# A change to a kernel

A Trainium2 kernel in Tile. Each change is traced through the code before it is run; then its result is given, and at the end why.

## The inputs

From the reference program:

~~~python
D_MODEL = 1024
BATCH = 1
SEQ = 256
DEPTH = 2
GRID_W = 64
CTX_LEN = 256
LN_EPS = 1e-5
HEAD_DIM = 64
N_HEADS_A = D_MODEL // (2 * HEAD_DIM)
V_DIM = 2 * HEAD_DIM
QK_W = N_HEADS_A * 2 * HEAD_DIM
V_W = N_HEADS_A * V_DIM
ATTN_OUT = V_W
ATTN_SCALE = HEAD_DIM ** -0.5
Q_BLOCK = 128
ROPE_BASE = 10000.0
ROPE_AXIS_PAIRS = HEAD_DIM // 4
CHUNK = 128
SGU_GROUPS = 4
SGU_W = D_MODEL // 2
SGU_GC = SGU_W // SGU_GROUPS
AB_IN = 2 * QK_W + V_W + 2 * SGU_W
AB_OUT = ATTN_OUT + SGU_W
AB_SPLITS = [QK_W, 2 * QK_W, 2 * QK_W + V_W, 2 * QK_W + V_W + SGU_W]
POOL_WINDOWS = (2, 4, 8, 16)
N_POOL_GROUPS = len(POOL_WINDOWS)
POOL_W = D_MODEL
POOL_GC = POOL_W // N_POOL_GROUPS
P_HEADS = 8
N_KEYS = 128
N_EXPERTS = N_KEYS * N_KEYS
P_TOPK = 16
D_KEY = 256
D_KEY_HALF = D_KEY // 2
PEER_BLOCK = 128
kernel_name = 'hybrid_diffattn_sgu_pool_peer_trunk'
_drawn_inputs = setup_inputs
def setup_inputs(seed: int = 0) -> dict:
    key = jax.random.key(seed)
    ks = jax.random.split(key, 24)
    n_even = (DEPTH + 1) // 2
    n_odd = DEPTH // 2
    beta = (8.0 * DEPTH) ** -0.25
    def nrm(k, shape, s):
        return jax.random.normal(k, shape, jnp.float32) * s
    return {
        'x': nrm(ks[0], (BATCH, SEQ, D_MODEL), 1.0),
        'c': nrm(ks[1], (BATCH, D_MODEL), 1.0),
        'ctx': nrm(ks[2], (BATCH, CTX_LEN, D_MODEL), 1.0),
        'c_ctx': nrm(ks[3], (D_MODEL,), 1.0),
        'ada_w': nrm(ks[4], (DEPTH, D_MODEL, 6 * D_MODEL), 0.5 * D_MODEL ** -0.5),
        'ada_b': nrm(ks[5], (DEPTH, 6 * D_MODEL), 0.02),
        'ln_g': 1.0 + nrm(ks[6], (DEPTH, 2, D_MODEL), 0.05),
        'ln_b': nrm(ks[7], (DEPTH, 2, D_MODEL), 0.02),
        'ab_w_in': nrm(ks[8], (n_even, D_MODEL, AB_IN), D_MODEL ** -0.5),
        'ab_w_out': nrm(ks[9], (n_even, AB_OUT, D_MODEL), beta * AB_OUT ** -0.5),
        'diff_lam': nrm(ks[10], (n_even, 4, HEAD_DIM), 0.1),
        'diff_norm_g': 1.0 + nrm(ks[11], (n_even, V_DIM), 0.05),
        'sgu_ln_g': 1.0 + nrm(ks[12], (n_even, SGU_W), 0.05),
        'sgu_ln_b': nrm(ks[13], (n_even, SGU_W), 0.02),
        'sgu_w': nrm(ks[14], (n_even, SGU_GROUPS, CHUNK, CHUNK), CHUNK ** -0.5),
        'sgu_b': 1.0 + nrm(ks[15], (n_even, SGU_GROUPS, CHUNK), 0.1),
        'pool_w_in': nrm(ks[16], (n_odd, D_MODEL, POOL_W), D_MODEL ** -0.5),
        'pool_w_grp': nrm(ks[17], (n_odd, N_POOL_GROUPS, POOL_GC, POOL_GC), POOL_GC ** -0.5),
        'pool_scale': 1.0 + nrm(ks[18], (n_odd, POOL_W), 0.1),
        'pool_w_out': nrm(ks[19], (n_odd, POOL_W, D_MODEL), beta * POOL_W ** -0.5),
        'peer_wq': nrm(ks[20], (DEPTH, D_MODEL, P_HEADS * D_KEY), D_MODEL ** -0.5),
        'peer_keys': nrm(ks[21], (DEPTH, P_HEADS, 2, N_KEYS, D_KEY_HALF), D_KEY_HALF ** -0.5),
        'peer_u': nrm(ks[22], (DEPTH, N_EXPERTS, D_MODEL), D_MODEL ** -0.5),
        'peer_v': nrm(ks[23], (DEPTH, N_EXPERTS, D_MODEL), beta),
    }
def setup_inputs(seed=0):
    import zlib
    import numpy as np
    out = dict(_drawn_inputs(seed))
    spreads = {}
    factors = {'ada_b': 2.857,
     'diff_lam': 5.657,
     'diff_norm_g': 7.875,
     'sgu_ln_g': 25.37,
     'sgu_ln_b': 48.688,
     'sgu_b': 7.365,
     'pool_scale': 5.159}
    for name, (base, spread) in spreads.items():
        noise = np.random.default_rng([zlib.crc32(name.encode()), seed]).standard_normal(out[name].shape)
        drawn = base * np.exp(spread * noise) if base else spread * noise
        out[name] = __import__('jax').numpy.asarray(drawn.astype(out[name].dtype))
    for name, factor in factors.items():
        out[name] = (out[name] * factor).astype(out[name].dtype)
    return out
~~~

## The kernel

This version passes the check below. Parts that the changes do not touch are left out, as marked.

~~~python
import math
from collections import deque
from contextlib import ExitStack
import numpy as np
import concourse.bass as bass
import concourse.tile as tile
from concourse import mybir
from concourse.masks import make_identity
FT = mybir.dt.float32
FR = mybir.dt.float32r
BF = mybir.dt.bfloat16
I32 = mybir.dt.int32
U32 = mybir.dt.uint32
AF = mybir.ActivationFunctionType
OP = mybir.AluOpType
AX = mybir.AxisListType
PSUM = bass.MemoryType.PSUM
D = 1024
S = 256
NK = 128
ALPHA = 4.0 ** 0.25
EPS = 1e-5
LAM_INIT = 0.8 - 0.6 * math.exp(0.0)
WINDOWS = (2, 4, 8, 16)
class Build:
    def __init__(self, tc, a, out):
# ... lines 27 to 33 stand in the diff
        self.items.append(dict(src=None, run=fn))
    def load(self, it):
        it["raw"] = self.stream.tile([128, 1024], FT, name="raw", bufs=4)
        self.nc.sync.dma_start(it["raw"], it["src"])
    def split(self, it):
# ... lines 39 to 42 left out
        lo = self.stream.tile([128, 1024], FR, name="lo", bufs=3)
        nc.scalar.activation(hi, it["raw"], AF.Copy)
        eng = nc.vector if it["lo"] == "v" else nc.gpsimd
        eng.tensor_sub(lo, it["raw"], hi.bitcast(FT))
        it["hi"], it["lo_t"] = hi, lo
    def work(self, budget):
        while self.bg and budget > 0:
# ... lines 50 to 58 stand in the diff
            it["n"] = n
        state = dict(loaded=0, cut=0)
        def ahead(n):
            while state["cut"] < min(n + 3, len(ws)):
                while state["loaded"] < min(state["cut"] + 4, len(ws)):
# ... lines 64 to 67 left out
        for it in self.items:
            if it["src"] is None:
                it["run"]()
                continue
            ahead(it["n"])
            if it["split"]:
# ... lines 74 to 84 stand in the diff
        mm(out, s[0], m[1], start=False, stop=False)
        mm(out, s[1], m[0], start=False, stop=stop)
    def parts(self, hi, lo, src):
        self.nc.scalar.activation(hi, src, AF.Copy)
        self.nc.vector.tensor_sub(lo, src, hi.bitcast(FT))
    def pt(self):
        return self.psum.tile([128, 512], FT, name="pt", bufs=4)
    def pa(self):
        return self.psum.tile([128, 512], FT, name="pa", bufs=4)
    def rsqrt(self, x, w):
# ... lines 95 to 106 stand in the diff
        w = src.shape[-1]
        st = p.tile([128, 2, 6], FT, name="ln_st", bufs=2)
        mv = p.tile([128, 2], FT, name="ln_mv", bufs=2)
        n = w // 512
        for j in range(n):
            nc.vector.bn_stats(st[:, j], src[:, 512 * j:512 * j + 512])
        nc.vector.bn_aggr(mv, st[:, :n])
        ve = p.tile([128, 1], FT, name="ln_ve", bufs=2)
        nc.vector.tensor_scalar(ve, mv[:, 1:2], EPS, None, op0=OP.add)
        rs = self.rsqrt(ve, 1)
        nc.vector.tensor_scalar(dst, src, mv[:, 0:1], rs, op0=OP.subtract, op1=OP.mult)
    def htiles(self):
        hi = [self.hpool.tile([128, 4, 256], FR, name="h", bufs=4) for _ in range(2)]
        lo = [self.hpool.tile([128, 4, 256], FR, name="h", bufs=4) for _ in range(2)]
# ... lines 121 to 123 left out
    def to_hT(self, pool, xh, sc, bi):
# ... lines 125 to 127 left out
        for nb in range(2):
            s = slice(128 * nb, 128 * nb + 128)
            for q in range(2):
# ... lines 131 to 134 left out
                for k in range(4):
                    kk = 4 * q + k
                    if k % 2:
                        nc.vector.tensor_scalar(full[q][:, k, s], p[:, 128 * k:128 * k + 128], sc[:, kk:kk + 1],
                                                bi[:, kk:kk + 1], op0=OP.mult, op1=OP.add)
                    else:
# ... lines 141 to 162 stand in the diff
        s = self.const.tile([128, 8], FT, name=f"hs{l}{m}")
        t = self.const.tile([128, 8], FT, name=f"hb{l}{m}")
        nc.vector.scalar_tensor_tensor(s, sc, 1.0, g, op0=OP.add, op1=OP.mult)
# ... lines 166 to 172 stand in the diff
                if i == 0:
                    acc[:] = [self.pa() for _ in range(4)]
                for nb in range(2):
                    s = stat(k, nb)
# ... lines 177 to 189 stand in the diff
            elif k == 1:
                st["sum"] = pool.tile([128, 1024], FT, name="aacc", bufs=1)
                nc.gpsimd.tensor_tensor(st["sum"], w, st["acc"], op=OP.add)
                st["acc"] = st["sum"]
            else:
                nc.gpsimd.tensor_tensor(st["acc"], w, st["acc"], op=OP.add)
        def end():
            acc = st["acc"]
            if kind == "col":
                p = self.pt()
                for k in range(8):
# ... lines 201 to 215 stand in the diff
            es.enter_context(tc.manual_schedule())
            self.const = es.enter_context(tc.tile_pool(name="const", bufs=1))
            self.small = es.enter_context(tc.tile_pool(name="small", bufs=1))
            self.hpool = es.enter_context(tc.tile_pool(name="hpool", bufs=1))
            self.stream = es.enter_context(tc.tile_pool(name="stream", bufs=1))
            self.psum = es.enter_context(tc.tile_pool(name="psum", bufs=1, space=PSUM))
            dram = es.enter_context(tc.tile_pool(name="dram", bufs=1, space=bass.MemoryType.DRAM))
            c = self.const
            self.ident = c.tile([128, 128], FT, name="ident")
            make_identity(nc, self.ident)
            self.ones = c.tile([128, 1], FT, name="ones")
# ... lines 227 to 254 left out
    def first(self, es):
        nc, tc, a = self.nc, self.tc, self.a
        st = {}
        px, pg, pt_, pl = ExitStack(), ExitStack(), ExitStack(), ExitStack()
        acc = []
        def start():
            P = st["P"] = px.enter_context(tc.tile_pool(name="first", bufs=1))
            G = st["G"] = pg.enter_context(tc.tile_pool(name="gate", bufs=1))
            st["hc"] = [P.tile([128, 4, 256], FR, name=f"hc{q}") for q in range(4)]
            st["rope"] = P.tile([128, 2, 256], FT, name="rope")
            nc.scalar.dma_start(st["rope"], a["rope"])
            st["perm"] = P.tile([128, 128], FT, name="perm")
# ... lines 267 to 292 left out
            st["cat"] = [P.tile([128, 12, 256], FR, name=f"cat{i}") for i in range(2)]
            st["uT"] = G.tile([128, 4, 256], FT, name="uT")
# ... lines 295 to 304 left out
                        row = st["G"].tile([2, 1024], FT, name="adrow", bufs=1)
# ... lines 306 to 315 left out
        for q in range(4):
            def run(raw, q=q):
# ... lines 318 to 327 left out
                self.parts(hi, lo, x)
                if q == 3:
                    P = st["P"]
# ... lines 331 to 339 stand in the diff
            for j, k in enumerate(ks):
                cs = slice(w * j, w * j + w)
# ... lines 342 to 350 left out
        for t in range(4):
            def run(hi, lo, t=t):
# ... lines 353 to 376 left out
            t = st["G"].tile([128, 4, 128], FT, name="sgt", bufs=2)
            nc.vector.tensor_add(t, p.rearrange("p (g c) -> p g c", g=4), st["sgu_b"].rearrange("p (g c) -> p g c", g=4))
            nc.vector.tensor_mul(t, t, st["uT"][:, :, s])
            self.parts(st["cat"][0][:, 8:12, s], st["cat"][1][:, 8:12, s], t)
        for t in range(4):
            def run(hi, lo, t=t):
                if t % 2 == 0:
                    st["gu"] = self.pa()
                transposed(hi, lo, [(st["gu"][:, 256 * (t % 2):256 * (t % 2) + 256], self.h)])
                if t % 2:
                    nc.scalar.activation(st["uT"][:, t - 1:t + 1], st["gu"].rearrange("p (a b) -> p a b", a=2), AF.Gelu_apprx_tanh)
            def after(t=t):
                ada_step()
                if t == 3:
                    for nb in range(2):
                        spatial(nb)
                    pg.close()
                    T = st["T"] = pt_.enter_context(tc.tile_pool(name="attn", bufs=1))
            self.item(w[n], run, after=after)
# ... lines 396 to 410 stand in the diff
            mx = T.tile([128, 2, 4], FT, name="amx", bufs=3)
            e = []
            q, k = st["q", g], st["k", g]
            for m in range(2):
                ms = slice(64 * m, 64 * m + 64)
# ... lines 416 to 427 left out
        def turn(g, h, nb):
            T = st["T"]
            if nb == 0:
                st["aT", g, h] = [T.tile([128, 4, 256], FR, name=f"aT{i}", bufs=2) for i in range(2)]
            e = st.pop(("e", g, h, nb))
            p = self.pt()
            for b in range(4):
                nc.tensor.transpose(p[:, 128 * b:128 * b + 128], e[:, 128 * b:128 * b + 128], self.ident)
            s = slice(128 * nb, 128 * nb + 128)
            aT = st["aT", g, h]
            self.parts(aT[0][:, :, s], aT[1][:, :, s], p.rearrange("p (a b) -> p a b", a=4))
        def mix(g, h):
            T = st["T"]
            aT = st.pop(("aT", g, h))
            v = st["v", g]
            if h == 0:
                st["sq"] = T.tile([128, 2, 256], FT, name="sq", bufs=2)
                st["og"] = T.tile([128, 2, 256], FT, name="og", bufs=2)
            p = self.pt()
            hs = slice(128 * h, 128 * h + 128)
            for b in range(4):
                self.mm3(p[:, :256], (v[0][:, b, hs], v[1][:, b, hs]), (aT[0][:, b], aT[1][:, b]), b == 0, b == 3)
            nc.scalar.activation(st["sq"][:, h], p[:, :256], AF.Square)
            nc.scalar.activation(st["og"][:, h], p[:, :256], AF.Copy, scale=st["ng8"])
# ... lines 452 to 479 stand in the diff
                    p = self.pa()
                    transposed(hi, lo, [(p[:, :256], self.h), (p[:, 256:], hc)])
                    st["p"] = p
                def after(g=g, t=t):
                    if t == 0:
                        T = st["T"]
# ... lines 486 to 496 stand in the diff
                    st["p"] = self.pa()
                    transposed(hi, lo, [(st["p"][:, :256], self.h)])
# ... lines 499 to 505 stand in the diff
                    if t == 0:
                        st["pv"] = [self.pa() for _ in range(4)]
                    f = [lambda k: self.h(k, slice(0, 128)), lambda k: self.h(k, slice(128, 256)),
                         lambda k: hc(k, slice(0, 128)), lambda k: hc(k, slice(128, 256))]
                    natural(list(range(4 * t, 4 * t + 4)), 256, hi, lo, [(p[:, :256], x) for p, x in zip(st["pv"], f)])
                    if t == 1:
# ... lines 512 to 558 stand in the diff
        pA, pR, pG, pV = ExitStack(), ExitStack(), ExitStack(), ExitStack()
        acc = []
        def start():
            st["A"] = [pA.enter_context(tc.tile_pool(name="A0", bufs=1)).tile([128, 64, 256], FT, name="A0")]
            st["R"] = pR.enter_context(tc.tile_pool(name="route", bufs=1))
            G = st["G"] = pG.enter_context(tc.tile_pool(name="gmap", bufs=1, side="right"))
            R = st["R"]
            st["topv"] = R.tile([128, 2, 8, 2, 16], FT, name="topv")
            st["topi"] = R.tile([128, 2, 8, 2, 16], U32, name="topi")
            st["best"] = R.tile([128, 2, 8, 16], FT, name="best")
            st["pos"] = R.tile([128, 2, 8, 16], U32, name="pos")
# ... lines 570 to 577 stand in the diff
            for k in range(8):
                cs = slice(128 * k, 128 * k + 128)
# ... lines 580 to 582 left out
            for k in range(8):
                cs = slice(128 * k, 128 * k + 128)
# ... lines 585 to 597 stand in the diff
            for nb in range(2):
                s = slice(128 * nb, 128 * nb + 128)
# ... lines 600 to 618 stand in the diff
            v = st["topv"][:, nb, h]
            cd = st["R"].tile([128, 80], FT, name="cand", bufs=2)
            nc.vector.tensor_scalar(cd[:, 0:16], v[:, 1], v[:, 0, 0:1], None, op0=OP.add)
            nc.vector.tensor_tensor(cd[:, 16:72].rearrange("p (a b) -> p a b", b=8), v[:, 0, 1:8][:, :, None].to_broadcast([128, 7, 8]),
                                    v[:, 1, 0:8][:, None, :].to_broadcast([128, 7, 8]), op=OP.add)
            nc.vector.tensor_scalar(cd[:, 72:80], v[:, 0, 8:16], v[:, 1, 0:1], None, op0=OP.add)
            top16(st["best"][:, nb, h], st["pos"][:, nb, h], cd)
        def decode_a():
            R = st["R"]
            W = [128, 256]
            pos = st["pos"].rearrange("p a b c -> p (a b c)")
# ... lines 630 to 667 left out
        def turn():
            R = st["R"]
# ... lines 670 to 675 left out
            for nb in range(2):
                nc.tensor.transpose(p[:, 128 * nb:128 * nb + 128], st["best"][:, nb].rearrange("p a b -> p (a b)"), self.ident)
            g = R.tile([128, 256], FT, name="gt")
            nc.vector.tensor_copy(g, p[:, :256])
            for i in range(3):
# ... lines 681 to 688 stand in the diff
            def wide(x):
# ... lines 690 to 718 stand in the diff
                    st["p"] = self.pa()
                tile_mm(st["p"][:, 256 * (j % 2):256 * (j % 2) + 256], hi, lo)
            def after(j=j):
# ... lines 722 to 776 stand in the diff
            nc.scalar.dma_start(st["row"], self.growd[l][1].to_broadcast([128, 1024]))
            st["ada"] = deque()
            if l == 0:
                for j, kind in ((0, "col"), (1, "col"), (2, "row"), (3, "col"), (4, "col"), (5, "row")):
                    st["ada"].extend(self.ada(V, 1, j, kind, self.adac[:, 1, j] if kind == "col" else self.growd[1][j // 3]))
        self.hook(middle)
        def gate_tiles(g):
# ... lines 784 to 810 stand in the diff
    def second(self, es):
        nc, tc, a = self.nc, self.tc, self.a
        st = {}
        px = ExitStack()
        z, acc = [], []
        def start():
# ... lines 817 to 823 stand in the diff
            st["xs"] = P.tile([128, 2, 1024], FT, name="xs")
            rows = []
            for x in ("ln_g", "ln_b"):
                r = P.tile([128, 1024], FT, name=x)
                nc.scalar.dma_start(r, a[x][0, 1:2].to_broadcast([128, 1024]))
                rows.append(r)
            for nb in range(2):
                nc.gpsimd.tensor_tensor(st["xs"][:, nb], t[nb], rows[0], op=OP.mult)
                nc.gpsimd.tensor_tensor(st["xs"][:, nb], st["xs"][:, nb], rows[1], op=OP.add)
            st["grow"] = P.tile([128, 1024], FT, name="grow")
# ... lines 834 to 841 left out
        rows = [a["pool_w_in"][128 * k:128 * k + 128] for k in range(8)]
# ... lines 843 to 849 left out
        for nb in range(2):
# ... lines 851 to 866 left out
        for t in range(2):
            def run(hi, lo, t=t):
                for gg in range(2):
# ... lines 870 to 879 left out
                    self.parts(st["y"][0][:, 2 * g:2 * g + 2], st["y"][1][:, 2 * g:2 * g + 2], st["yf"][:, 2 * g:2 * g + 2])
            self.item(a["pool_w_grp"][t], run)
        rows = [a["pool_w_out"][128 * k:128 * k + 128] for k in range(8)]
        def stat(k, nb):
            s = slice(128 * nb, 128 * nb + 128)
# ... lines 885 to 908 stand in the diff
            for x in ("ln_g", "ln_b"):
                r = P.tile([128, 1024], FT, name=x)
                nc.scalar.dma_start(r, a[x][1, 1:2].to_broadcast([128, 1024]))
                rows.append(r)
# ... lines 913 to 917 left out
def _constants():
    pos = np.arange(S)
# ... lines 920 to 922 left out
    rope = np.stack([np.concatenate([cos] * 4), np.concatenate([-sin, sin] * 2)], axis=1)
    perm = np.zeros((128, 128))
# ... lines 925 to 934 left out
    return dict(rope=rope.astype(f), perm=perm.astype(f), pool_m=np.ascontiguousarray(pm).astype(f))
def _layout(i):
# ... lines 937 to 955 left out
    a["diff_norm_g"] = g["diff_norm_g"].reshape(128, 1)
    a["sgu_ln_g"], a["sgu_ln_b"] = g["sgu_ln_g"], g["sgu_ln_b"]
    a["sgu_wT"] = g["sgu_w"][0].transpose(2, 0, 1).reshape(128, 512)
    a["sgu_b"] = g["sgu_b"].reshape(1, 512)
    a["pool_w_in"], a["pool_w_out"] = g["pool_w_in"][0], g["pool_w_out"][0]
# ... lines 961 to 967 stand in the diff
    return {k: c(v) for k, v in a.items()}
def program(nc, arrays):
    a = {}
    for k, v in arrays.items():
        a[k] = nc.dram_tensor("in_" + k, v.shape, mybir.dt.from_np(v.dtype), kind="ExternalInput").ap()
# ... lines 973 to 983 left out
~~~

## The check

Each version is built for the chip and then run in the instruction-level simulator with its race detector on. The run must end, and the outputs must be finite and agree with the reference within bounds. A version can fail by a data race, a semaphore race, a deadlock, NaN or inf, wrong values, a read of memory that it has not written, or a refusal by the build. The simulator fills memory that was never written with NaN and refuses most reads of bytes that still belong to an earlier tile. Tile gives a tile its slot at its first write; tiles of one tag take their slots in the order in which the code first writes them, while other ready work may be reordered; a deadlock over slots is found when the kernel is built.

## Change 1, to the kernel above

~~~diff
--- before.py
+++ after.py
@@ -27,7 +27,7 @@
         self.tc, self.nc, self.a, self.out = tc, tc.nc, a, out
         self.items = []
         self.bg = deque()
-        self.pos = 0
+        self.next = []
     def item(self, src, run, split=True, budget=2.0, lo="v", after=None):
         self.items.append(dict(src=src, run=run, split=split, budget=budget, lo=lo, after=after))
     def hook(self, fn):
@@ -50,9 +50,17 @@
             cost, fn = self.bg.popleft()
             fn()
             budget -= cost
+    def defer(self, fn):
+        self.next.append(fn)
+    def settle(self):
+        fns, self.next = self.next, []
+        for f in fns:
+            f()
     def drain(self):
-        while self.bg:
-            self.bg.popleft()[1]()
+        while self.bg or self.next:
+            if self.bg:
+                self.bg.popleft()[1]()
+            self.settle()
     def run_items(self):
         ws = [it for it in self.items if it["src"] is not None]
         for n, it in enumerate(ws):
@@ -74,11 +82,14 @@
                 it["run"](it["hi"], it["lo_t"])
             else:
                 it["run"](it["raw"])
+            self.settle()
             if it["after"]:
                 it["after"]()
             self.work(it["budget"])
             for k in ("raw", "hi", "lo_t", "run", "after"):
                 it.pop(k, None)
+    def lo_engine(self, t):
+        return "g" if t < 40 or t % 2 else "v"
     def mm3(self, out, s, m, start, stop):
         mm = self.nc.tensor.matmul
         mm(out, s[0], m[0], start=start, stop=False)
@@ -95,12 +106,17 @@
         nc, p = self.nc, self.small
         y = p.tile([128, 16], FT, name="rs_y", bufs=2)[:, :w]
         t = p.tile([128, 16], FT, name="rs_t", bufs=2)[:, :w]
+        r = p.tile([128, 16], FT, name="rs_r", bufs=2)[:, :w]
         nc.vector.tensor_scalar(y.bitcast(I32), x.bitcast(I32), -0.5, 1597463007.0, op0=OP.mult, op1=OP.add)
-        for _ in range(3):
-            nc.vector.tensor_mul(t, y, y)
-            nc.vector.tensor_mul(t, t, x)
-            nc.vector.tensor_scalar(t, t, -0.5, 1.5, op0=OP.mult, op1=OP.add)
-            nc.vector.tensor_mul(y, y, t)
+        nc.vector.tensor_mul(r, y, y)
+        nc.vector.tensor_mul(r, r, x)
+        nc.vector.tensor_scalar(t, r, 0.375, -1.25, op0=OP.mult, op1=OP.add)
+        nc.vector.tensor_mul(t, t, r)
+        nc.vector.scalar_tensor_tensor(y, t, 1.875, y, op0=OP.add, op1=OP.mult)
+        nc.vector.tensor_mul(r, y, y)
+        nc.vector.tensor_mul(r, r, x)
+        nc.vector.tensor_scalar(r, r, -0.5, 1.5, op0=OP.mult, op1=OP.add)
+        nc.vector.tensor_mul(y, y, r)
         return y
     def norm(self, dst, src):
         nc, p = self.nc, self.small
@@ -141,22 +157,22 @@
                         nc.scalar.activation(full[q][:, k, s], p[:, 128 * k:128 * k + 128], AF.Identity,
                                              scale=sc[:, kk:kk + 1], bias=bi[:, kk:kk + 1])
                 self.parts(self.hhi[q][:, :, s], self.hlo[q][:, :, s], full[q][:, :, s])
-    def resid_norm(self, pool, acc, res, alpha, grow):
-        nc = self.nc
-        xh = []
+    def resid_norm(self, acc, res, grow, ts, xs):
+        nc, p = self.nc, self.small
+        sm = p.tile([128, 2], FT, name="n_sm", bufs=2)
+        va = p.tile([128, 2], FT, name="n_va", bufs=2)
         for nb in range(2):
-            t = pool.tile([128, 1024], FT, name="rt", bufs=2)
+            t = ts[nb]
             for c in range(2):
                 s = slice(512 * c, 512 * c + 512)
                 nc.vector.tensor_mul(t[:, s], acc[2 * nb + c], grow[:, s])
-            if alpha is None:
-                nc.vector.tensor_add(t, t, res[:, nb])
-            else:
-                nc.vector.scalar_tensor_tensor(t, res[:, nb], alpha, t, op0=OP.mult, op1=OP.add)
-            x = pool.tile([128, 1024], FT, name="xh", bufs=2)
-            self.norm(x, t)
-            xh.append(x)
-        return xh
+            nc.vector.scalar_tensor_tensor(t, res[nb], ALPHA, t, op0=OP.mult, op1=OP.add, accum_out=sm[:, nb:nb + 1])
+            nc.vector.tensor_scalar(sm[:, nb:nb + 1], sm[:, nb:nb + 1], -1.0 / D, None, op0=OP.mult)
+            nc.scalar.activation(res[nb], t, AF.Square, bias=sm[:, nb:nb + 1], accum_out=va[:, nb:nb + 1])
+        nc.vector.tensor_scalar(va, va, 1.0 / D, EPS, op0=OP.mult, op1=OP.add)
+        rs = self.rsqrt(va, 2)
+        for nb in range(2):
+            nc.vector.tensor_scalar(xs[nb], ts[nb], sm[:, nb:nb + 1], rs[:, nb:nb + 1], op0=OP.add, op1=OP.mult)
     def hcols(self, l, m, sc, sh):
         nc = self.nc
         g, b = self.lngc[:, l, m], self.lnbc[:, l, m]
@@ -166,7 +182,7 @@
         nc.vector.scalar_tensor_tensor(t, sc, 1.0, b, op0=OP.add, op1=OP.mult)
         nc.vector.tensor_add(t, t, sh)
         return s, t
-    def rowsum_product(self, acc, w_rows, stat, lo="v", budget=2.0, order=None, name=""):
+    def rowsum_product(self, acc, w_rows, stat, lo="v", order=None, after=None):
         ks = order or list(range(len(w_rows)))
         for i, k in enumerate(ks):
             def run(hi, lo_t, i=i, k=k):
@@ -177,13 +193,15 @@
                     for c in range(2):
                         cs = slice(512 * c, 512 * c + 512)
                         self.mm3(acc[2 * nb + c], s, (hi[:, cs], lo_t[:, cs]), i == 0, i == len(ks) - 1)
-            self.item(w_rows[k], run, lo=lo, budget=budget)
+            self.item(w_rows[k], run, lo=lo, after=after)
     def ada(self, pool, l, j, kind, dst):
         nc = self.nc
         st = {}
+        def load(k):
+            w = st["w", k] = pool.tile([128, 1024], FT, name="aw", bufs=3)
+            nc.sync.dma_start(w, self.a["ada_w"][l, 128 * k:128 * k + 128, 1024 * j:1024 * j + 1024])
         def step(k):
-            w = pool.tile([128, 1024], FT, name="aw", bufs=3)
-            nc.sync.dma_start(w, self.a["ada_w"][l, 128 * k:128 * k + 128, 1024 * j:1024 * j + 1024])
+            w = st.pop(("w", k))
             nc.scalar.activation(w, w, AF.Copy, scale=self.csil[:, k, 0:1])
             if k == 0:
                 st["acc"] = w
@@ -201,15 +219,22 @@
                     nc.tensor.matmul(p[:, k:k + 1], acc[:, 128 * k:128 * k + 128], self.ones[:, 0:1], start=True, stop=True)
                 nc.vector.tensor_add(dst, p[:, :8], self.adabc[:, l, j])
             else:
-                w = pool.tile([128, 1024], FT, name="aw", bufs=3)
-                nc.sync.dma_start(w[0:1], self.a["ada_b"][l:l + 1, 1024 * j:1024 * j + 1024])
+                w = st["w", 8]
                 for c in range(2):
                     s = slice(512 * c, 512 * c + 512)
                     p = self.pt()
                     nc.tensor.matmul(p[0:1], self.ones[:, 0:1], acc[:, s], start=True, stop=True)
                     nc.vector.tensor_add(w[0:1, s], p[0:1], w[0:1, s])
-                nc.sync.dma_start(dst, w[0:1])
-        return [(0.05, lambda k=k: step(k)) for k in range(8)] + [(1.0, end)]
+                nc.scalar.dma_start(dst, w[0:1])
+        def go(i):
+            if i < 8:
+                load(i)
+            elif kind == "row":
+                w = st["w", 8] = pool.tile([128, 1024], FT, name="aw", bufs=3)
+                nc.sync.dma_start(w[0:1], self.a["ada_b"][l:l + 1, 1024 * j:1024 * j + 1024])
+            if i >= 1:
+                step(i - 1)
+        return [lambda i=i: go(i) for i in range(9)] + [None, None, end]
     def build(self):
         nc, tc, a = self.nc, self.tc, self.a
         with ExitStack() as es:
@@ -331,9 +356,11 @@
                     st["ada"] = deque(self.ada(P, 0, 2, "row", self.growd[0][0]) + self.ada(P, 0, 3, "col", self.adac[:, 0, 3])
                                       + self.ada(P, 0, 4, "col", self.adac[:, 0, 4]) + self.ada(P, 0, 5, "row", self.growd[0][1]))
             self.item(a["xT" if q < 2 else "cT"][q % 2], run, split=False)
-        def ada_step():
-            if st["ada"]:
-                st["ada"].popleft()[1]()
+        def ada_step(n=1):
+            for _ in range(n):
+                f = st["ada"] and st["ada"].popleft()
+                if f:
+                    f()
         def hc(k, s=slice(0, 256)):
             return st["hc"][k // 4][:, k % 4, s], st["hc"][2 + k // 4][:, k % 4, s]
         def natural(ks, w, hi, lo, outs):
@@ -396,15 +423,17 @@
             n += 1
         def rope(dst, h, p):
             T = st["T"]
-            raw = T.tile([128, 256], FT, name="rp", bufs=2)
+            raw = T.tile([128, 256], FT, name="rp", bufs=3)
             nc.scalar.activation(raw, p, AF.Copy)
-            pp = self.pt()
-            nc.tensor.matmul(pp[:, :256], st["perm"], raw, start=True, stop=True)
-            t = T.tile([128, 256], FT, name="rt1", bufs=2)
-            nc.vector.tensor_mul(t, pp[:, :256], st["rope"][:, 1])
-            nc.vector.tensor_mul(raw, raw, st["rope"][:, 0])
-            nc.vector.tensor_add(t, t, raw)
-            self.parts(dst[0][:, h, :256], dst[1][:, h, :256], t)
+            def rest():
+                pp = self.pt()
+                nc.tensor.matmul(pp[:, :256], st["perm"], raw, start=True, stop=True)
+                t = T.tile([128, 256], FT, name="rt1", bufs=2)
+                nc.gpsimd.tensor_tensor(raw, raw, st["rope"][:, 0], op=OP.mult)
+                nc.vector.tensor_mul(t, pp[:, :256], st["rope"][:, 1])
+                nc.vector.tensor_add(t, t, raw)
+                self.parts(dst[0][:, h, :256], dst[1][:, h, :256], t)
+            self.defer(rest)
         def scores(g, h, nb):
             T = st["T"]
             s = slice(128 * nb, 128 * nb + 128)
@@ -452,28 +481,39 @@
         def rms(g):
             T = st["T"]
             p = self.pt()
+            sq, o = st["sq"], st["og"]
             for h in range(2):
                 for nb in range(2):
-                    nc.tensor.matmul(p[:, 2 * h + nb:2 * h + nb + 1], st["sq"][:, h, 128 * nb:128 * nb + 128], self.ones,
+                    nc.tensor.matmul(p[:, 2 * h + nb:2 * h + nb + 1], sq[:, h, 128 * nb:128 * nb + 128], self.ones,
                                      start=True, stop=True)
             ms = T.tile([128, 4], FT, name="ms", bufs=2)
             nc.vector.tensor_scalar(ms, p[:, :4], 1.0 / 128, EPS, op0=OP.mult, op1=OP.add)
             rs = self.rsqrt(ms, 4)
-            p = self.pt()
-            for j in range(4):
-                nc.tensor.transpose(p[:, 128 * j:128 * j + 128], rs[:, j:j + 1].to_broadcast([128, 128]), self.ident)
-            o = st["og"]
-            nc.vector.tensor_mul(o, o, p.rearrange("p (a b) -> p a b", a=2))
-            self.parts(st["cat"][0][:, 2 * g:2 * g + 2], st["cat"][1][:, 2 * g:2 * g + 2], o)
-        def heads(g):
-            def sc(h, nb):
-                return 3.0, lambda: scores(g, h, nb)
-            def tu(h, nb):
-                return 0.8, lambda: turn(g, h, nb)
-            def mi(h):
-                return 0.2, lambda: mix(g, h)
-            return [sc(0, 0), sc(0, 1), tu(0, 0), sc(1, 0), tu(0, 1), sc(1, 1), mi(0), tu(1, 0), tu(1, 1), mi(1),
-                    (2.0, lambda: rms(g))]
+            def rest():
+                p = self.pt()
+                for j in range(4):
+                    nc.tensor.transpose(p[:, 128 * j:128 * j + 128], rs[:, j:j + 1].to_broadcast([128, 128]), self.ident)
+                nc.vector.tensor_mul(o, o, p.rearrange("p (a b) -> p a b", a=2))
+                self.parts(st["cat"][0][:, 2 * g:2 * g + 2], st["cat"][1][:, 2 * g:2 * g + 2], o)
+            self.defer(rest)
+        def unit(u):
+            if 2 <= u < 18:
+                g, r = divmod(u - 2, 4)
+                turn(g, r // 2, r % 2)
+            if u >= 4 and u % 2 == 0:
+                g, r = divmod(u - 4, 4)
+                mix(g, r // 2)
+            if u >= 7 and u % 4 == 3:
+                rms((u - 7) // 4)
+            if u < 16:
+                g, r = divmod(u, 4)
+                scores(g, r // 2, r % 2)
+        def units(n=1):
+            for _ in range(n):
+                if st["unit"] < 20:
+                    unit(st["unit"])
+                    st["unit"] += 1
+        st["unit"] = 0
         for g in range(4):
             for t in range(2):
                 def run(hi, lo, t=t):
@@ -486,11 +526,13 @@
                         st["k", g] = [T.tile([128, 2, 512], FR, name=f"kT{i}", bufs=2) for i in range(2)]
                         st["q", g] = [T.tile([128, 2, 256], FR, name=f"qT{i}", bufs=2) for i in range(2)]
                         st["v", g] = [T.tile([128, 4, 256], FR, name=f"v{i}", bufs=2) for i in range(2)]
-                    ada_step()
+                    ada_step(2)
                     k = st["k", g]
                     rope(k, t, st["p"][:, :256])
                     self.parts(k[0][:, t, 256:], k[1][:, t, 256:], st["p"][:, 256:])
-                self.item(w[n], run, after=after, budget=4.0)
+                    if g:
+                        units()
+                self.item(w[n], run, after=after)
                 n += 1
             for t in range(2):
                 def run(hi, lo):
@@ -499,7 +541,7 @@
                 def after(g=g, t=t):
                     ada_step()
                     rope(st["q", g], t, st["p"][:, :256])
-                self.item(w[n], run, after=after, budget=2.0)
+                self.item(w[n], run, after=after)
                 n += 1
             for t in range(2):
                 def run(hi, lo, t=t, g=g):
@@ -512,47 +554,47 @@
                         v = st["v", g]
                         for b in range(4):
                             self.parts(v[0][:, b], v[1][:, b], st["pv"][b][:, :256])
-                        self.bg.extend(heads(g))
-                self.item(w[n], run, after=ada_step, budget=4.0)
+                def after(g=g):
+                    ada_step()
+                    if g:
+                        units()
+                self.item(w[n], run, after=after)
                 n += 1
         def columns():
-            while st["ada"]:
-                st["ada"].popleft()[1]()
             st["hs"], st["hb"] = self.hcols(0, 0, self.adac[:, 0, 4], self.adac[:, 0, 3])
-        self.hook(columns)
+        st["cols"] = columns
         rows = [a["ab_w_out"][128 * k:128 * k + 128] for k in range(12)]
         def stat(k, nb):
-            if k == 6:
-                self.drain()
+            if k == 5 and nb == 0:
+                st["cols"]()
+            if k == 6 and nb == 0:
+                while st["unit"] < 20:
+                    units()
+                    self.settle()
             s = slice(128 * nb, 128 * nb + 128)
             return st["cat"][0][:, k, s], st["cat"][1][:, k, s]
-        self.rowsum_product(acc, rows, stat, order=[8, 9, 10, 11, 0, 1, 2, 3, 4, 5, 6, 7], budget=5.0)
+        self.rowsum_product(acc, rows, stat, order=[8, 9, 10, 11, 0, 1, 2, 3, 4, 5, 6, 7],
+                            after=lambda: (ada_step(), units()))
         def finish():
-            self.drain()
             pt_.close()
             L = pl.enter_context(tc.tile_pool(name="late", bufs=1))
-            res = L.tile([128, 2, 1024], FT, name="res")
-            nc.scalar.dma_start(res, a["x"].rearrange("(b p) d -> p b d", p=128))
+            res = [L.tile([128, 1024], FT, name=f"res{i}") for i in range(2)]
+            for nb in range(2):
+                nc.scalar.dma_start(res[nb], a["x"][128 * nb:128 * nb + 128])
             grow = L.tile([128, 1024], FT, name="grow")
             nc.scalar.dma_start(grow, self.growd[0][0].to_broadcast([128, 1024]))
-            xh = self.resid_norm(L, acc, res, ALPHA, grow)
-            self.to_hT(L, xh, st["hs"], st["hb"])
-            self.spill(L, xh, 0)
+            self.mixed(L, acc, res, grow, 0, st["hs"], st["hb"])
             pl.close()
             px.close()
         self.hook(finish)
-    def spill(self, L, xh, l):
-        nc, a = self.nc, self.a
-        rows = []
-        for x in ("ln_g", "ln_b"):
-            r = L.tile([128, 1024], FT, name="s" + x)
-            nc.scalar.dma_start(r, a[x][l, 0:1].to_broadcast([128, 1024]))
-            rows.append(r)
+    def mixed(self, L, acc, res, grow, l, hs, hb):
+        nc = self.nc
+        ts = [L.tile([128, 1024], FT, name=f"rt{i}") for i in range(2)]
+        xh = [L.tile([128, 1024], FT, name=f"xh{i}") for i in range(2)]
+        self.resid_norm(acc, res, grow, ts, xh)
+        self.to_hT(L, xh, hs, hb)
         for nb in range(2):
-            nc.gpsimd.tensor_tensor(xh[nb], xh[nb], rows[0], op=OP.mult)
-            nc.gpsimd.tensor_tensor(xh[nb], xh[nb], rows[1], op=OP.add)
-            nc.gpsimd.tensor_scalar(xh[nb], xh[nb], ALPHA, 0.0, op0=OP.mult, op1=OP.add)
-            nc.gpsimd.dma_start(self.xhd[l][nb], xh[nb])
+            nc.scalar.dma_start(self.xhd[l][nb], xh[nb])
     def peer(self, es, l):
         nc, tc, a = self.nc, self.tc, self.a
         st = {}
@@ -570,8 +612,7 @@
             st["i1d"] = G.tile([128, 256, 2], BF, name="i1d")
             st["i2d"] = G.tile([128, 256, 2], BF, name="i2d")
             st["gd"] = [G.tile([128, 256, 2], BF, name=f"gd{i}") for i in range(3)]
-            st["chunks"] = 0
-            st["done"] = 0
+            st.update(chunks=0, done=0, ch=0, hot=[], maps=[])
         self.hook(start)
         def tile_mm(out, hi, lo):
             mm = nc.tensor.matmul
@@ -585,13 +626,9 @@
                 mm(out, lo[:, cs], self.h(k)[0], start=False, stop=k == 7)
         def query(h, p):
             R = st["R"]
-            q = [R.tile([128, 2, 256], FR, name=f"q{i}", bufs=1) for i in range(2)]
+            q = [R.tile([128, 2, 256], FR, name=f"q{i}", bufs=2) for i in range(2)]
             self.parts(q[0], q[1], p.rearrange("p (a b) -> p a b", a=2))
-            kr = R.tile([128, 2, 128], FT, name="kr", bufs=1)
-            nc.scalar.dma_start(kr, a["keysT"][l, h])
-            ks = [R.tile([128, 2, 128], FR, name=f"ks{i}", bufs=1) for i in range(2)]
-            self.parts(ks[0], ks[1], kr)
-            st["q", h] = q, ks
+            st["q", h] = q, [x[:, h] for x in st["keys"]]
         def score(h):
             q, ks = st.pop(("q", h))
             p = self.pt()
@@ -600,19 +637,21 @@
                 for x in range(2):
                     c = 256 * nb + 128 * x
                     self.mm3(p[:, c:c + 128], (q[0][:, x, s], q[1][:, x, s]), (ks[0][:, x], ks[1][:, x]), True, True)
-            sc = st["R"].tile([128, 2, 2, 128], FT, name="sc", bufs=2)
+            sc = st["R"].tile([128, 2, 2, 128], FT, name="sc", bufs=9)
             nc.scalar.activation(sc, p.rearrange("p (a b c) -> p a b c", a=2, b=2), AF.Copy)
             st["s", h] = sc
+            for nb in range(2):
+                self.bg.append((1.3, lambda nb=nb: top(h, nb, 0)))
+                self.bg.append((1.3, lambda nb=nb: top(h, nb, 1)))
+                self.bg.append((1.1, lambda nb=nb: pairs(h, nb)))
         def top16(v, i, src):
             nc.vector.max(v[:, 0:8], src)
             nc.vector.max_index(i[:, 0:8], v[:, 0:8], src)
             nc.vector.match_replace(src, v[:, 0:8], src, -3.0e38)
             nc.vector.max(v[:, 8:16], src)
             nc.vector.max_index(i[:, 8:16], v[:, 8:16], src)
-        def top(h, nb):
-            sc = st["s", h]
-            for x in range(2):
-                top16(st["topv"][:, nb, h, x], st["topi"][:, nb, h, x], sc[:, nb, x])
+        def top(h, nb, x):
+            top16(st["topv"][:, nb, h, x], st["topi"][:, nb, h, x], st["s", h][:, nb, x])
         def pairs(h, nb):
             if nb:
                 st.pop(("s", h))
@@ -681,8 +720,8 @@
                 nc.vector.tensor_copy(st["gd"][i], g[:, :, None].to_broadcast([128, 256, 2]))
                 if i < 2:
                     nc.vector.tensor_sub(g, g, st["gd"][i][:, :, 0])
-        def gate_map(ch):
-            R, A = st["G"], st["A"]
+        def one_hots(ch):
+            G = st["G"]
             ns = slice(4 * ch, 4 * ch + 4)
             shape = [128, 4, 64, 2]
             io = self.iota.rearrange("p (a b) -> p a b", b=2)[:, None].to_broadcast(shape)
@@ -690,29 +729,42 @@
                 return x[:, ns][:, :, None, :].to_broadcast(shape)
             def v4(x):
                 return x.rearrange("p n (a b) -> p n a b", b=2)
-            e2 = R.tile([128, 4, 128], BF, name="e2", bufs=2)
-            e1 = R.tile([128, 4, 128], BF, name="e1", bufs=2)
+            e2 = G.tile([128, 4, 128], BF, name="e2", bufs=2)
+            e1 = G.tile([128, 4, 128], BF, name="e1", bufs=2)
             nc.vector.tensor_tensor(v4(e2), io, wide(st["i2d"]), op=OP.is_equal)
             nc.vector.tensor_tensor(v4(e1), io, wide(st["i1d"]), op=OP.is_equal)
             m = []
             for i in range(3):
-                x = R.tile([128, 4, 128], BF, name=f"m{i}", bufs=2)
+                x = G.tile([128, 4, 128], BF, name=f"m{i}", bufs=2)
                 nc.vector.tensor_tensor(v4(x), v4(e1), wide(st["gd"][i]), op=OP.mult)
                 m.append(x)
+            return ch, e2, m
+        def map_product(ch, e2, m):
             p = self.pt()
             for j in range(4):
                 for i in range(3):
                     nc.tensor.matmul(p[:, 128 * j:128 * j + 128], e2[:, j], m[i][:, j], start=i == 0, stop=i == 2)
+            return ch, p
+        def apply_map(ch, p):
+            ns = slice(4 * ch, 4 * ch + 4)
             d = st["done"]
             pv = p.rearrange("p (n i) -> p i n", n=4)
             for i in range(2):
-                x, y = A[i][:, :, ns], pv[:, 64 * i:64 * i + 64]
+                x, y = st["A"][i][:, :, ns], pv[:, 64 * i:64 * i + 64]
                 e = min(max(d - 64 * i, 0), 64)
                 if e:
                     nc.vector.tensor_tensor(x[:, :e], x[:, :e], y[:, :e], op=OP.mult)
                 if e < 64:
                     nc.scalar.activation(x[:, e:], y[:, e:], AF.Copy)
             st["chunks"] = ch + 1
+        for j in range(2):
+            def run(raw, j=j):
+                x = raw.rearrange("p (h c k) -> p h c k", h=4, c=2)
+                hs = slice(4 * j, 4 * j + 4)
+                if j == 0:
+                    st["keys"] = [st["R"].tile([128, 8, 2, 128], FR, name=f"keys{i}") for i in range(2)]
+                self.parts(st["keys"][0][:, hs], st["keys"][1][:, hs], x)
+            self.item(a["keysT"][l, j], run, split=False)
         for j in range(16):
             def run(hi, lo, j=j):
                 if j % 2 == 0:
@@ -722,55 +774,58 @@
                 if j % 2:
                     h = j // 2
                     query(h, st["p"])
-                    self.bg.append((0.0, lambda: None))
-                    st["todo"] = [(0.7, lambda: score(h))] + [(2.6, lambda nb=nb: top(h, nb)) for nb in range(2)] + \
-                                 [(1.3, lambda nb=nb: pairs(h, nb)) for nb in range(2)]
-                elif j:
-                    pass
-            def late(j=j):
-                if j % 2 == 0 and j:
-                    self.bg.extend(st.pop("todo"))
-            self.item(a["wq"][l, j], run, after=lambda f=after, g=late: (g(), f()), budget=3.0, lo="g")
+                    self.defer(lambda: score(h))
+            self.item(a["wq"][l, j], run, after=after, budget=2.4, lo="g")
         def opened():
             pR.close()
             st["A"].append(pA.enter_context(tc.tile_pool(name="A1", bufs=1)).tile([128, 64, 256], FT, name="A1"))
         def routed():
-            self.bg.extend(st.pop("todo"))
             self.bg.append((2.0, decode_a))
             for nb in range(2):
                 for g in range(2):
                     for x in range(2):
                         self.bg.append((3.5, lambda nb=nb, x=x, g=g: lookup(nb, x, g)))
-            self.bg.append((1.0, gates))
-            self.bg.append((2.0, turn))
+            self.bg.append((1.5, gates))
+            self.bg.append((0.0, lambda: self.defer(turn)))
+            self.bg.append((9.0, lambda: None))
             self.bg.append((0.0, opened))
-            for ch in range(64):
-                self.bg.append((2.5, lambda ch=ch: gate_map(ch)))
+        def evacuate(t, p):
+            A, g = st["A"][t // 64], 4 * st["chunks"]
+            i = t % 64
+            pv = p.rearrange("p (a b) -> p a b", a=2)
+            if g:
+                x = st["G"].tile([128, 512], FT, name="gl", bufs=2)[:, :2 * g].rearrange("p (a b) -> p a b", a=2)
+                nc.scalar.activation(x, pv[:, :, :g], AF.Gelu_apprx_tanh)
+                nc.vector.tensor_mul(A[:, i - 1:i + 1, :g], A[:, i - 1:i + 1, :g], x)
+            if g < 256:
+                nc.scalar.activation(A[:, i - 1:i + 1, g:], pv[:, :, g:], AF.Gelu_apprx_tanh)
+            st["done"] = t + 1
+        def gate_step():
+            if st["maps"]:
+                apply_map(*st["maps"].pop(0))
+            if st["hot"]:
+                st["maps"].append(map_product(*st["hot"].pop(0)))
+            if st["ch"] < 64:
+                st["hot"].append(one_hots(st["ch"]))
+                st["ch"] += 1
         for t in range(128):
             def run(hi, lo, t=t):
-                if t == 0:
-                    st["first"] = True
                 if t % 2 == 0:
-                    st["p"] = self.pa()
+                    st["pp"], st["p"] = st.get("p"), self.pa()
                 tile_mm(st["p"][:, 256 * (t % 2):256 * (t % 2) + 256], hi, lo)
+                if t % 2 == 0 and t:
+                    evacuate(t - 1, st["pp"])
             def after(t=t):
                 if t == 0:
                     routed()
-                if t % 2 == 0:
-                    return
-                A, p, g = st["A"][t // 64], st["p"], 4 * st["chunks"]
-                i = t % 64
-                pv = p.rearrange("p (a b) -> p a b", a=2)
-                if g:
-                    x = st["G"].tile([128, 512], FT, name="gl", bufs=2)[:, :2 * g].rearrange("p (a b) -> p a b", a=2)
-                    nc.scalar.activation(x, pv[:, :, :g], AF.Gelu_apprx_tanh)
-                    nc.vector.tensor_mul(A[:, i - 1:i + 1, :g], A[:, i - 1:i + 1, :g], x)
-                if g < 256:
-                    nc.scalar.activation(A[:, i - 1:i + 1, g:], pv[:, :, g:], AF.Gelu_apprx_tanh)
-                st["done"] = t + 1
-            self.item(a["uT"][l, t], run, after=after, budget=2.6, lo="g" if t % 3 == 0 else "v")
+                if len(st["A"]) == 2:
+                    gate_step()
+            self.item(a["uT"][l, t], run, after=after, budget=2.4, lo=self.lo_engine(t))
         def middle():
             self.drain()
+            evacuate(127, st["p"])
+            while st["ch"] < 64 or st["hot"] or st["maps"]:
+                gate_step()
             pG.close()
             V = st["V"] = pV.enter_context(tc.tile_pool(name="vphase", bufs=1, side="right"))
             st["row"] = V.tile([128, 1024], FT, name="row", bufs=1)
@@ -784,27 +839,35 @@
             w = [self.hpool.tile([128, 4, 256], FR, name="h", bufs=4) for _ in range(2)]
             self.parts(w[0], w[1], st["A"][g // 16][:, 4 * (g % 16):4 * (g % 16) + 4])
             st["w", g] = w
+        def residual(i):
+            V = st["V"]
+            if i == 0:
+                st["xa"] = [V.tile([128, 1024], FT, name="aw", bufs=3) for _ in range(2)]
+                for nb in range(2):
+                    nc.scalar.dma_start(st["xa"][nb], self.xhd[l][nb])
+                return
+            x, op, tag = (("ln_g", OP.mult, "aw"), ("ln_b", OP.add, "aacc"))[i - 1]
+            row = V.tile([128, 1024], FT, name=tag, bufs=3 if tag == "aw" else 1)
+            nc.scalar.dma_start(row, a[x][l, 0:1].to_broadcast([128, 1024]))
+            for nb in range(2):
+                nc.gpsimd.tensor_tensor(st["xa"][nb], st["xa"][nb], row, op=op)
         def stat(k, nb):
             g = k // 4
             if k == 0 and nb == 0:
                 gate_tiles(0)
             if k % 4 == 1 and nb == 0 and g + 1 < 32:
                 gate_tiles(g + 1)
-            if nb == 0 and st["ada"] and k >= 4:
-                st["ada"].popleft()[1]()
+            f = nb == 0 and k >= 2 and st["ada"] and st["ada"].popleft()
+            if f:
+                f()
+            if nb == 0 and k in (90, 96, 102):
+                residual((k - 90) // 6)
             s = slice(128 * nb, 128 * nb + 128)
             return st["w", g][0][:, k % 4, s], st["w", g][1][:, k % 4, s]
         rows = [a["peer_v"][l, 128 * t:128 * t + 128] for t in range(128)]
         self.rowsum_product(acc, rows, stat)
         def finish():
-            while st["ada"]:
-                st["ada"].popleft()[1]()
-            V = st["V"]
-            xa = []
-            for nb in range(2):
-                x = V.tile([128, 1024], FT, name="aw", bufs=3)
-                nc.scalar.dma_start(x, self.xhd[l][nb])
-                xa.append(x)
+            V, xa = st["V"], st["xa"]
             ts = [V.tile([128, 1024], FT, name="aw", bufs=3), V.tile([128, 1024], FT, name="aacc", bufs=1)]
             self.peer_out = acc, xa, st["row"], ts, pV, pA
         self.hook(finish)
@@ -817,7 +880,8 @@
             pacc, xa, row, ts, pV, pA = self.peer_out
             hs, hb = self.hcols(0, 1, self.adac[:, 1, 1], self.adac[:, 1, 0])
             st["h1"] = self.hcols(1, 0, self.adac[:, 1, 4], self.adac[:, 1, 3])
-            t = self.mid_norm(pacc, xa, row, ts)
+            t = ts
+            self.resid_norm(pacc, xa, row, ts, ts)
             pA.close()
             P = st["P"] = px.enter_context(tc.tile_pool(name="second", bufs=1))
             self.to_hT(P, t, hs, hb)
@@ -885,24 +949,14 @@
             return st["y"][0][:, k, s], st["y"][1][:, k, s]
         self.rowsum_product(acc, rows, stat)
         def finish():
-            xh = self.resid_norm(st["P"], acc, st["xs"], ALPHA, st["grow"])
-            self.to_hT(st["P"], xh, *st["h1"])
-            self.spill(st["P"], xh, 1)
+            self.mixed(st["P"], acc, [st["xs"][:, nb] for nb in range(2)], st["grow"], 1, *st["h1"])
             px.close()
         self.hook(finish)
-    def mid_norm(self, acc, xa, row, ts):
-        nc = self.nc
-        for nb, t in enumerate(ts):
-            for c in range(2):
-                s = slice(512 * c, 512 * c + 512)
-                nc.vector.tensor_mul(t[:, s], acc[2 * nb + c], row[:, s])
-            nc.vector.tensor_add(t, t, xa[nb])
-            self.norm(t, t)
-        return ts
     def last(self):
         nc, tc, a = self.nc, self.tc, self.a
         acc, xa, row, ts, pV, pA = self.peer_out
-        t = self.mid_norm(acc, xa, row, ts)
+        t = ts
+        self.resid_norm(acc, xa, row, ts, ts)
         pA.close()
         with tc.tile_pool(name="last", bufs=1) as P:
             rows = []
@@ -961,7 +1015,7 @@
     a["pool_w_grp"] = g["pool_w_grp"][0].reshape(2, 2, 2, 128, 256).transpose(0, 3, 1, 2, 4).reshape(2, 128, 1024)
     a["pool_scalec"] = cols(g["pool_scale"][0])
     a["wq"] = np.stack([tr(g["peer_wq"][l], 0, 16) for l in range(2)])
-    a["keysT"] = g["peer_keys"].transpose(0, 1, 4, 2, 3)
+    a["keysT"] = g["peer_keys"].reshape(2, 2, 4, 2, 128, 128).transpose(0, 1, 5, 2, 3, 4).reshape(2, 2, 128, 1024)
     a["uT"] = g["peer_u"].reshape(2, 128, 128, 8, 128).transpose(0, 1, 4, 3, 2).reshape(2, 128, 128, 1024)
     a["peer_v"] = g["peer_v"]
     a.update(_constants())
~~~

### Trace

**1. Hunks in order.** `__init__`: `self.pos` becomes `self.next`. `defer`, `settle` and a new `drain`: closures run after the next streamed run. `run_items`: `settle()` between run and after. `lo_engine`: picks gpsimd or vector. `rsqrt`: third tile `rs_r`, new polynomial. `resid_norm`: `accum_out` sums, overwrites `res`. `rowsum_product`: takes `after`. `ada`: loads one step ahead, 11 entries per list. `ada_step(n)`. `rope`: `rp` bufs 3, deferred tail. `rms`: deferred tail. `heads` becomes `unit`/`units`. Row phase: `cols` moves into `stat`, where a loop of `units` and `settle` replaces the drain. `mixed` replaces `spill`. `peer`: keys streamed, `q` bufs 2, `sc` bufs 9, gate map in three stages, evacuation one pair late, `residual`. `second`/`last` call `resid_norm`. `keysT` gets a new layout.

**2. rsqrt.** With r = x·y², the code makes `t = (0.375r - 1.25)·r`, then `y = (t + 1.875)·y`. That is y(15/8 - 10r/8 + 3r²/8), the cubic step. One Newton step follows. A start error of about 3.4 % falls to roughly 1e-4, then near fp32 rounding. The tile is 16 wide; w is 1, 2 or 4. Numerically sound.

**3. resid_norm.** `sm` receives the row sum through `accum_out`, then is scaled by -1/D, so it is -mean. Square with bias `sm` sums (t - mean)² into `va`; 1/D and EPS follow. `(ts + sm)*rs` matches the old result. Writing squares into `res[nb]` is harmless only if nobody reads it later: `res` in `first` dies with `pl.close()`, `xs` with `px.close()`, and `xa` has no printed later reader. The residual weight: `spill` used to premultiply by ALPHA; now `xhd` holds bare xh, `residual` applies ln_g and ln_b, and `scalar_tensor_tensor(t, res[nb], ALPHA, t, ...)` applies ALPHA once. `xs` was never premultiplied. All operands are SBUF fp32 except `acc`, the single PSUM input of its multiply. The Trainium skill (ScalarE) describes a per-partition bias and an accumulator output, which is the form used.

**4. Is ada finished in time?** Four lists of 11 make 44 entries. Calls: the four gv items and the four u items give 4 each; each g gives 2·2 + 2 + 2 = 8, so 32; rows give 12. `cols` runs at k=5 after nine row afters: 40 + 9 = 49 ≥ 44. The last row of list 5 is therefore written too. Slots: `go(1)` loads w1 and makes w0 the acc; `go(2)` loads w2 and forms `aacc`, releasing w0 and w1; `go(3)` finds a slot. Row bias w8 is loaded at i=8, and `end` comes three calls later. In peer 0, 66 entries run from k=2 to k=67, ahead of `residual(0)` at k=90. Then `xa` takes two `aw`, the ln_g row the third, the ln_b row `aacc`; both rows are read before `ts` takes those slots.

**5. Units and deferred work.** For g=1..3 there are four units each, so u=0..11. Unit 0 at g=1 reads q of g=0, whose second `rest` settled after the first v run. K slots: g=2 reuses those of g=0, read by units 0–3, already issued. V slots: `v` of g=2 is written in the run of v t=1; `mix(0,1)` is u=6, in the after of v t=0. It precedes the write, so the slot frees. g=3: `mix(1,1)` at u=10 holds in the same way.

`aT` has bufs 2: u=6 writes the third while (0,1) is live, and (0,0) ended at u=4. `e` has at most two live because turn precedes scores in a unit.

Rows: afters of 8, 9, 10, 11, 0, 1, 2, 3 run u=12..19. `rms(2)` is u=15 after row 11; its tail settles after row 0, before k=4 reads cat 4. `rms(3)` is u=19 after row 3, settled after row 4, before k=6. `rms(1)` settles after row 8, before k=2. Nothing is left for `finish`, so its lost `drain` closes.

**6. PSUM slots.** During v t=0's after, `pv` holds all four `pa`. Does `scores` ask for a `pa`? Its allocation is left out. The old code ran the last heads from `bg` during the rows while `acc` held the same four, so a `pa` request there would already have blocked: the accumulators free only after the last row. Printed units use `pt`, consumed at once. `map_product` keeps one `pt` over a step, and `apply_map` consumes it before the next is made.

**7. Keys and query.** Reshape (2,2,4,2,128,128) is (l, j, h, c, key, d); the transpose gives (l, j, d, h, c, key). `x` is viewed as p (h c k), so `keys[:, h]` is [d, c, key], as `score` wants. Both key items stand before wq j=0. `score(h)` runs after the next run; score 7 settles after uT t=0 and before `routed`, so `decode_a` queues behind every `pairs`. `st["s", h]` is popped only in the nb=1 `pairs`, after both tops.

**8. Does `opened` close R before `turn`?** The queue is `gates`, `defer(turn)`, a 9.0 blank, `opened`. Work budget is 2.4, so the blank ends that call; the next work follows the next settle, where `turn` has run. `drain` settles after every pop. Closed.

**9. Gate and evacuation.** The pair t=0,1 is evacuated in run 2 from `pp`; pair 126,127 in `middle`. Backlog of some 20 entries at t=0 plus about a dozen more, near two per item, opens A1 around t=25, far before evacuating pair 64,65 needs it. About 100 gate steps remain for 66. For a chunk applied at `done`=d, rows below d are multiplied and others receive the map; `evacuate` multiplies columns below 4·chunks and writes the rest. Each element receives both factors exactly once. At the end, `g=256` fills `gl` exactly 512 wide. E2/m have two slots, with product before the next one-hots.

**10. Space.** R grows: keys 16 − 3, q +4, sc +14 KiB, so 31 KiB. Printed R sums near 50 KiB; `lookup` tiles are left out, so the total cannot be formed. The same region later takes A1, 64 KiB, beside G (about 19 KiB), so R has about 64 KiB available at least. This is the open risk.

**11. Other engines.** The new gpsimd operations in `rope`, `residual` and the lo split touch only SBUF; the Trainium skill (GPSIMD) bars PSUM alone. `rope`'s `rp` copy is made before the `pa` slot is given up.

**12. Weighing.** No failing line is found. The riskiest new access is the reuse of R's bytes by A1 with `turn` deferred; the 9.0 blank entry closes it. Residual doubt lies in R's hidden tiles and in the accumulator form of `scalar_tensor_tensor`. The forecast is a pass.

Verdict before the run: it passes the check (chance of passing: 77 in 100).

### Result

The version passed the check.

## Why change 1 passed

A near version produced NaN or inf:

~~~text
NonfiniteError: grow01_99 has 131072 nan elements, 100%
~~~

From that version to this one:

~~~diff
--- before.py
+++ after.py
@@ -527,5 +527,5 @@
                         st["q", g] = [T.tile([128, 2, 256], FR, name=f"qT{i}", bufs=2) for i in range(2)]
                         st["v", g] = [T.tile([128, 4, 256], FR, name=f"v{i}", bufs=2) for i in range(2)]
-                    ada_step()
+                    ada_step(2)
                     k = st["k", g]
                     rope(k, t, st["p"][:, :256])
~~~

The gate row `self.growd[0][1]` was easiest to break, because the change removes the loop in `columns` that emptied `st["ada"]`. Four lists of 12 entries (nine `go` calls, two `None` and `end`) must now be spent by counted calls. The u items give 4. Each g gives 4 from k, 2 from q and 2 from v, so 32. The rows give 12. With 4 more from the gv items that is 52 calls for 48 entries with four to spare, and the last `end` runs at call 48, in the after of the eighth row item. What keeps this right is `ada_step(2)` in the k items' `after`.

With `ada_step()` there, each g gives 6, so the total is 4 + 4 + 24 + 12 = 44. Four entries stay queued, the fourth list's `end` among them, so `nc.scalar.dma_start(dst, w[0:1])` never writes that row. The three earlier lists finish by call 36, before `columns` runs after call 41. The message fits: `grow01_99` is likely `self.growd[0][1]`, and 131072 is 128 × 1024, the shape of `self.growd[l][1].to_broadcast([128, 1024])` in `middle`. All of it is NaN, as never-written memory is.

The call count comes from the code; the NaN fill is the check's stated rule.

On a chip. No chip run of this version is shown, and a pass in the simulator leaves that open.

The trace in hindsight. The forecast was right. Step 4 asked the right question but miscounted: a list has 12 entries, not the 11 of steps 1 and 4. So 48 entries meet 40 + 9 = 49 calls before `columns`, and the last `end` comes at call 48, in the after of the eighth row item, before `middle` reads the row. Likewise peer 0 has 72 entries, not 66, and they run from k=2 to k=73, still ahead of `residual(0)` at k=90. The near version's run bears out that this count matters.

Step 9 is loose: "opens A1 around t=25". With the printed costs, 20 entries go two per item through t=9, the lookups end at t=17, the blank falls at t=18 and `opened` at t=19. That leaves 108 gate steps for 66, so its conclusion stands.

Step 6 rested on the left-out lines of `scores` and argued from the older code. Step 10 left R's total open because the lines of `lookup` are left out. The pass settles the space doubt and the accumulator form of `scalar_tensor_tensor` for the build and simulator only.

To carry over. When a change replaces a loop that empties a work queue by a fixed number of calls per item, count entries against calls up to the first reader of the last entry's output.
